# A change to a kernel

A Trainium2 kernel in Tile. Each change is traced through the code before it is run; then its result is given, and at the end why.

## The inputs

From the reference program:

~~~python
D_MODEL = 1024
BATCH = 1
SEQ = 512
DEPTH = 1
ROPE_THETA = 10000.0
NORM_EPS = 1e-6
GN_EPS = 1e-5
RET_HEADS = 4
RET_DK = 64
RET_DV = 128
RET_CHUNK = 128
NSA_HEADS = 8
NSA_KV_HEADS = 2
NSA_DK = 64
NSA_GROUP = NSA_HEADS // NSA_KV_HEADS
CMP_BLOCK = 32
CMP_STRIDE = 16
CMP_HID = 256
SLC_BLOCK = 64
SLC_TOPK = 16
SLC_LOCAL = 2
WINDOW = 512
NSA_QBLOCK = 128
SEL_BIG = 1e9
NEG = -1e30
D_RET = RET_HEADS * RET_DV
D_NSA = NSA_HEADS * NSA_DK
D_MIX = D_RET + D_NSA
RET_QK = RET_HEADS * RET_DK
NSA_KV = NSA_KV_HEADS * NSA_DK
NSA_GATES = 3 * NSA_HEADS
SPLITS = [RET_QK, RET_QK, D_RET, D_RET, D_NSA] + [NSA_KV] * 6 + [NSA_GATES]
IN_COLS = sum(SPLITS)
D_FF = 2816
CONV_WIDTH = 3
kernel_name = 'hybrid_retention_nsa_convffn_sandwich'
_drawn_inputs = setup_inputs
def setup_inputs(seed: int = 0) -> dict:
    key = jax.random.key(seed)
    ks = jax.random.split(key, 20)
    L = DEPTH
    def nrm(k, shape, scale):
        return jax.random.normal(k, shape, jnp.float32) * scale
    def gain(k, shape):
        return 1.0 + 0.02 * jax.random.normal(k, shape, jnp.float32)
    return {
        'x': nrm(ks[0], (BATCH, SEQ, D_MODEL), 1.0),
        'norm_mix_pre': gain(ks[1], (L, D_MODEL)),
        'w_in': nrm(ks[2], (L, D_MODEL, IN_COLS), D_MODEL ** -0.5),
        'ret_gn_w': gain(ks[3], (L, D_RET)),
        'cmp_k_pos': nrm(ks[4], (L, CMP_BLOCK, NSA_DK), 0.02),
        'cmp_k_w1': nrm(ks[5], (L, CMP_BLOCK * NSA_DK, CMP_HID), (CMP_BLOCK * NSA_DK) ** -0.5),
        'cmp_k_w2': nrm(ks[6], (L, CMP_HID, NSA_DK), CMP_HID ** -0.5),
        'cmp_v_pos': nrm(ks[7], (L, CMP_BLOCK, NSA_DK), 0.02),
        'cmp_v_w1': nrm(ks[8], (L, CMP_BLOCK * NSA_DK, CMP_HID), (CMP_BLOCK * NSA_DK) ** -0.5),
        'cmp_v_w2': nrm(ks[9], (L, CMP_HID, NSA_DK), CMP_HID ** -0.5),
        'w_out': nrm(ks[10], (L, D_MIX, D_MODEL), D_MIX ** -0.5),
        'norm_mix_post': gain(ks[11], (L, D_MODEL)),
        'norm_ffn_pre': gain(ks[12], (L, D_MODEL)),
        'ffn_w_up': nrm(ks[13], (L, D_MODEL, 2 * D_FF), D_MODEL ** -0.5),
        'ffn_conv': nrm(ks[14], (L, CONV_WIDTH, 2 * D_FF), CONV_WIDTH ** -0.5),
        'ffn_w_down': nrm(ks[15], (L, D_FF, D_MODEL), D_FF ** -0.5),
        'norm_ffn_post': gain(ks[16], (L, D_MODEL)),
    }
def setup_inputs(seed=0):
    import zlib
    import numpy as np
    out = dict(_drawn_inputs(seed))
    spreads = {}
    factors = {'ret_gn_w': 3.929,
     'cmp_k_pos': 64.0,
     'cmp_v_pos': 6.579,
     'norm_mix_post': 3.439,
     'norm_ffn_pre': 3.483,
     'norm_ffn_post': 17.482}
    for name, (base, spread) in spreads.items():
        noise = np.random.default_rng([zlib.crc32(name.encode()), seed]).standard_normal(out[name].shape)
        drawn = base * np.exp(spread * noise) if base else spread * noise
        out[name] = __import__('jax').numpy.asarray(drawn.astype(out[name].dtype))
    for name, factor in factors.items():
        out[name] = (out[name] * factor).astype(out[name].dtype)
    return out
~~~

## The kernel

This version passes the check below. Parts that the changes do not touch are left out, as marked.

~~~python
from contextlib import ExitStack
import numpy as np
import concourse.bacc as bacc
import concourse.bass as bass
import concourse.tile as tile
from concourse import mybir
F32 = mybir.dt.float32
F32R = mybir.dt.float32r
AF = mybir.ActivationFunctionType
ALU = mybir.AluOpType
AX = mybir.AxisListType
P = 128
D = 1024
S = 512
NT = 4
KT = 8
DFF = 2816
NF = DFF // P
NCMP = 31
NEG = -1e30
RH = 4
LOOKAHEAD = 2
TLS = False
SCALE = "ADAA"
ORDER = (0, 1, 2, 3)
QUANTA = (2, 3, 4, 5)
PRE = 6
def _rope_tables(pos, dim):
    inv = 1.0 / (10000.0 ** (np.arange(0, dim, 2, dtype=np.float32) / np.float32(dim)))
    ang = pos.astype(np.float32)[:, None] * inv.astype(np.float32)[None, :]
    c, s = np.cos(ang).astype(np.float32), np.sin(ang).astype(np.float32)
    return np.concatenate([c, c], 1), np.concatenate([-s, s], 1)
class _Pack:
    def __init__(self):
        self.parts, self.off, self.n = [], {}, 0
    def add(self, name, a):
        a = np.ascontiguousarray(a, dtype=np.float32).reshape(P, -1)
        self.off[name] = (self.n, a.shape[1])
        self.parts.append(a)
        self.n += a.shape[1]
    def array(self):
        return np.ascontiguousarray(np.concatenate(self.parts, 1))
def _constants():
    pk = _Pack()
    pk.add("ident", np.eye(P))
    c, s = _rope_tables(np.arange(S), 64)
    pk.add("C", c.reshape(NT, P, 64).transpose(1, 0, 2))
    pk.add("S", s.reshape(NT, P, 64).transpose(1, 0, 2))
    i = np.arange(P)
# ... lines 50 to 64 left out
    cc, cs = _rope_tables(np.tile(end, 4), 64)
# ... lines 66 to 76 left out
    def kpack(m, n):
        k, c = m.shape
        return np.ascontiguousarray(m.reshape(k // (P * n), n, P, c).transpose(0, 2, 1, 3))
# ... lines 80 to 96 left out
    sm = _Pack()
# ... lines 98 to 107 left out
def _body(ctx, tc, io, out, soff, coff):
    nc = tc.nc
    cp = ctx.enter_context(tc.tile_pool(name="cp", bufs=1))
    st = ctx.enter_context(tc.tile_pool(name="st", bufs=4))
    gp = ctx.enter_context(tc.tile_pool(name="gp", bufs=1))
    pp = ctx.enter_context(tc.tile_pool(name="pp", bufs=1, space=bass.MemoryType.PSUM))
    act, dve, pool, sync = nc.scalar, nc.vector, nc.gpsimd, nc.sync
    class pe:
# ... lines 116 to 118 left out
        def note(i):
            if pe.anchor is not None:
                tc.add_manual_dep(i.ins, pe.anchor, mybir.DependencyInfo(
                    mybir.DependencyClass.NoSync, mybir.DependencyReason.DATA), reason="pace")
                pe.anchor = None
            pe.last = i.ins.name
            return i
        @staticmethod
        def matmul(*a, **k):
            return pe.note(nc.tensor.matmul(*a, **k))
        @staticmethod
        def transpose(*a, **k):
            return pe.note(nc.tensor.transpose(*a, **k))
    cnt = [0]
    def nm(s):
        cnt[0] += 1
        return f"{s}_{cnt[0]}"
    def s4(shape, dt=F32, n="s"):
        return gp.tile(shape, dt, name=nm(n), tag="s4", bufs=18)
    def k8(shape, dt=F32, n="k"):
        return gp.tile(shape, dt, name=nm(n), tag="k8", bufs=5)
    def s2(shape, dt=F32, n="t"):
        return gp.tile(shape, dt, name=nm(n), tag="s2", bufs=9)
    def pt(shape, n="P"):
        return gp.tile(shape, F32, name=nm(n), tag="P", bufs=8)
    def tiny(shape, n="y"):
        return gp.tile(shape, F32, name=nm(n), tag="tiny", bufs=16)
    def acc(n="acc"):
        return pp.tile([P, 512], F32, name=nm(n), tag="acc", bufs=4)
    def mps(n="m"):
        return pp.tile([P, 512], F32, name=nm(n), tag="m", bufs=3)
    def copy(o, i, scale=None):
        if scale is None:
            act.activation(o, i, AF.Copy)
        else:
            act.activation(o, i, AF.Copy, scale=scale)
    def f(ap):
        return ap.bitcast(F32)
    pieces = []
    for nme in ("w_rg", "w_k", "w_v"):
        pieces += [(io[nme][j], (2, io[nme].shape[3])) for j in range(4)]
    for j in range(4):
        pieces += [(io["w_nq"][j], (2, 512)), (io["w1k"][j], (4, 256)), (io["w1v"][j], (4, 256))]
    for nme in ("w_rqk", "w_rv", "wo0", "wo1"):
        pieces += [(io[nme][j], (2, 512)) for j in range(4)]
    pieces += [(io["wup"][i, gv], (KT, P)) for i in range(NF) for gv in range(2)]
    pieces += [(io["wdn"][k], (1, D)) for k in range(NF)]
    ready = []
    taken = [0]
    def lo_pool(i):
        return 24 <= i < 32
    def fetch():
        i = len(ready)
        if i >= len(pieces):
            return
        src, (a, b) = pieces[i]
        raw = st.tile([P, a, b], F32, name=nm("raw"), tag="raw", bufs=2)
        parts = [slice(q, q + 1) for q in range(a)] if i == 0 else [slice(0, a)]
        for q in parts:
            sync.dma_start(raw[:, q], src[:, q])
        wh = st.tile([P, a, b], F32R, name=nm("wh"), tag="wh", bufs=4)
        wl = st.tile([P, a, b], F32R, name=nm("wl"), tag="wl", bufs=4)
        eng = pool if lo_pool(i) else dve
        for q in parts:
            copy(wh[:, q], raw[:, q])
            eng.tensor_tensor(wl[:, q], raw[:, q], f(wh[:, q]), op=ALU.subtract)
        ready.append((wh, wl))
    def nextw():
        i = taken[0]
        taken[0] += 1
        while len(ready) < min(i + 1 + LOOKAHEAD, len(pieces)):
            fetch()
        return ready[i]
    sm = cp.tile([P, io["small"].shape[1]], F32, name="sm")
    act.dma_start(sm, io["small"])
    xh, xl = [], []
    nwo = soff["nw"][0]
    for j in range(4):
        raw = s4([P, 2, S], n="xraw")
        for a in range(2):
            sync.dma_start(raw[:, a, :], io["xT"][j, :, a, :])
        h, l = s4([P, 2, S], F32R, "xh"), s4([P, 2, S], F32R, "xl")
        for a in range(2):
            sc = sm[:, nwo + 2 * j + a:nwo + 2 * j + a + 1]
            copy(h[:, a, :], raw[:, a, :], scale=sc)
            dve.scalar_tensor_tensor(l[:, a, :], raw[:, a, :], sc, f(h[:, a, :]), op0=ALU.mult, op1=ALU.subtract)
        xh.append(h)
        xl.append(l)
        if len(ready) < 4:
            fetch()
    cn = cp.tile([P, io["consts"].shape[1]], F32, name="cn")
    sync.dma_start(cn, io["consts"])
    def C(name):
        o, n = coff[name]
        return cn[:, o:o + n]
    def M(name):
        o, n = soff[name]
        return sm[:, o:o + n]
    ident = C("ident")
    mhalf = cp.tile([P, 8], F32, name="mhalf")
    pool.memset(mhalf, -0.5)
    ropeC = C("C").rearrange("p (t d) -> p t d", t=NT)
    ropeS = C("S").rearrange("p (t d) -> p t d", t=NT)
    gnw = s2([P, 512], n="gnw")
    sync.dma_start(gnw, io["gnw"].to_broadcast([P, 512]))
    def rsqrt(o, var, n):
        pool.tensor_tensor(o, var, mhalf[:, :n], op=ALU.pow)
    ss = cp.tile([P, 4], F32, name="ss")
    rstd = cp.tile([P, 4], F32, name="rstd")
    nrstd = cp.tile([P, 4], F32, name="nrstd")
    ksr = cp.tile([P, 4, RH], F32, name="ksr")
    def input_norm():
        for t in range(NT):
            raw = s4([P, D], n="xnat")
            sync.dma_start(raw, io["x"][t * P:(t + 1) * P, :])
            act.activation(raw, raw, AF.Square, accum_out=ss[:, t:t + 1])
        dve.tensor_scalar(ss, ss, 1.0 / D, 1e-6, op0=ALU.mult, op1=ALU.add)
        rsqrt(rstd, ss, 4)
        dve.tensor_scalar(nrstd, rstd, -1.0, None, op0=ALU.mult)
        dve.tensor_tensor(ksr, rstd.unsqueeze(2).to_broadcast([P, 4, RH]),
                          C("ks").unsqueeze(1).to_broadcast([P, 4, RH]), op=ALU.mult)
    def mm3(o, ah, al, bh, bl, start, stop):
        pe.matmul(o, ah, bh, start=start, stop=False)
        pe.matmul(o, ah, bl, start=False, stop=False)
        pe.matmul(o, al, bh, start=False, stop=stop)
    def chunk(lh, ll, ncols, evac, fine=8):
        n = 0
        accs = [acc() for _ in range(NT)]
        for j in range(4):
            wh, wl = nextw()
            if j < 3:
                order = [(a, t) for a in range(2) for t in range(NT)]
            else:
                order = [(a, t) for t in range(NT) for a in range(2)]
            for a, t in order:
                ts = slice(t * P, (t + 1) * P)
                mm3(accs[t][:, :ncols], lh[j][:, a, ts], ll[j][:, a, ts], wh[:, a, :], wl[:, a, :],
                    j == 0 and a == 0, j == 3 and a == 1)
                n += 1
                if n % fine == 0 and n < 32:
                    yield
                if j == 3 and a == 1:
                    evac(t, accs[t])
        yield
    def rope(o, xr, nh, t, outdup=False, split=None, eng=dve):
        ct = ropeC[:, t, :].unsqueeze(1)
        st_ = ropeS[:, t, :].unsqueeze(1)
        a = s2([P, nh, 64], n="ra")
        b = s2([P, nh, 64], n="rb")
        eng.tensor_tensor(a, xr, ct.to_broadcast([P, nh, 64]), op=ALU.mult)
        eng.tensor_tensor(b[:, :, 0:32], xr[:, :, 32:64], st_[:, :, 0:32].to_broadcast([P, nh, 32]), op=ALU.mult)
# ... lines 270 to 273 left out
        elif split:
            for i, o in enumerate(split):
                eng.tensor_tensor(o.rearrange("p (h d) -> p h d", h=4), a[:, 4 * i:4 * i + 4, :],
                                  b[:, 4 * i:4 * i + 4, :], op=ALU.add)
        else:
            eng.tensor_tensor(o, a, b, op=ALU.add)
    def transpose4(src):
        m = mps("tp").rearrange("p (a b) -> p a b", a=4)
        for q in range(4):
            pe.transpose(m[:, q, :], src(q), ident)
        return m
    G = k8([P, NT, 512], n="G")
    def ev_rg(t, a):
        act.activation(G[:, t, :], a, AF.Silu, scale=rstd[:, t:t + 1])
        pool.tensor_tensor(G[:, t, :], G[:, t, :], gnw, op=ALU.mult)
    KH, KL = k8([P, 4, S], F32R, "KH"), k8([P, 4, S], F32R, "KL")
    TC = [k8([P, 16, 2, 2, 32], F32R, "Tc") for _ in range(2)]
    for kv in range(2):
        pool.memset(f(TC[kv][64:128, :, :, :, 31:32]), 0.0)
    pos = M("pos").rearrange("p (a j) -> p a j", a=2)
    def ev_k(t, a):
        ts = slice(t * P, (t + 1) * P)
        xr = s2([P, 4, 64], n="xr")
        copy(xr, a[:, 0:256].rearrange("p (h d) -> p h d", h=4), scale=rstd[:, t:t + 1])
        kcd = s2([P, 4, 2, 64], n="kcd")
        copy(kcd, a[:, 256:512].rearrange("p (h d) -> p h d", h=4).unsqueeze(2).to_broadcast([P, 4, 2, 64]),
             scale=rstd[:, t:t + 1])
        kd = s2([P, 4, 2, 64], n="kd")
        rope(kd, xr, 4, t, outdup=True)
        m = transpose4(lambda q: kd[:, q, :, :].rearrange("p a d -> p (a d)"))
        copy(KH[:, :, ts], m)
        dve.tensor_tensor(KL[:, :, ts], m, f(KH[:, :, ts]), op=ALU.subtract)
        m = transpose4(lambda q: kcd[:, q, :, :].rearrange("p a d -> p (a d)"))
        U = s2([P, 4, 8, 16], n="U")
        mv = m.rearrange("p (kv g) (n j) -> p kv (g n) j", kv=2, j=16)
# ... lines 309 to 311 left out
        for kv in range(2):
            for half in range(2):
# ... lines 314 to 316 left out
                n1 = 8 * t + 8 - half
                r = slice(64 * half, 64 * half + 64)
                src = U[r, 2 * kv:2 * kv + 2, u0:8, :]
                hi = TC[kv][r, :, 0, :, n0:n1].rearrange("p j g n -> p g n j")
                lo = TC[kv][r, :, 1, :, n0:n1].rearrange("p j g n -> p g n j")
                copy(hi, src)
                dve.tensor_tensor(lo, src, f(hi), op=ALU.subtract)
    VV = [s4([P, 2, 4, 2, 64], F32R, "VV") for _ in range(2)]
    gates = cp.tile([P, NT, 3, 8], F32, name="gates")
    def ev_v(t, a):
        av = a[:, 0:256].rearrange("p (h d) -> p h d", h=4)
        v = VV[t // 2][:, t % 2]
        copy(v[:, :, 0, :], av, scale=rstd[:, t:t + 1])
        dve.scalar_tensor_tensor(v[:, :, 1, :], av, rstd[:, t:t + 1], f(v[:, :, 0, :]), op0=ALU.mult, op1=ALU.subtract)
        g = gates[:, t].rearrange("p a b -> p (a b)")
        act.activation(g, a[:, 256:280], AF.Exp, scale=nrstd[:, t:t + 1])
        dve.tensor_scalar(g, g, 1.0, None, op0=ALU.add)
        dve.reciprocal(g, g)
    TQ = [s4([P, 4, 2, P], F32R, "TQ") for _ in range(NT)]
    def ev_nq(t, a):
        xr = s2([P, 8, 64], n="xr")
        copy(xr, a.rearrange("p (h d) -> p h d", h=8), scale=rstd[:, t:t + 1])
        qn = s2([P, 8, 64], n="qn")
        rope(qn, xr, 8, t)
        m = transpose4(lambda q: qn[:, 2 * q:2 * q + 2, :].rearrange("p a d -> p (a d)"))
        for e in range(2):
            r = slice(64 * e, 64 * e + 64)
            z = slice(64 - 64 * e, 128 - 64 * e)
            copy(TQ[t][r, :, e, :], m[r])
            dve.tensor_tensor(TQ[t][z, :, e, :], m[r], f(TQ[t][r, :, e, :]), op=ALU.subtract)
    KC = cp.tile([P, 2, 64], F32R, name="KC")
    VC = cp.tile([P, 2, 4, 2, 64], F32R, name="VC")
    pool.memset(f(VC), 0.0)
    cacc = []
    def compress_mm(kv, j4):
        if not cacc:
            cacc.extend([pp.tile([P, 512], F32, name=nm("cacc"), tag="pv", bufs=1), mps("cacc")])
        a = cacc[kv]
        wh, wl = nextw()
        for jj in range(4):
            j = 4 * j4 + jj
            lhs = TC[kv][:, j].rearrange("p a g n -> p (a g n)")
            pe.matmul(a[:, :256], lhs, wh[:, jj, :], start=j == 0, stop=False)
            pe.matmul(a[:, :256], lhs, wl[:, jj, :], start=False, stop=j == 15)
    def compress(kv):
# ... lines 362 to 389 left out
        else:
            hT = s2([P, 2, 2, 4, 32], n="hidT")
            for hc in range(2):
                src = m[:, hc * 64:hc * 64 + 64].rearrange("p (g n) -> p g n", g=2)
                dve.tensor_copy(hT[:, hc], src.unsqueeze(2).to_broadcast([P, 2, 4, 32]))
            o = mps("vc")
            for g in range(2):
                for hc in range(2):
# ... lines 398 to 400 left out
            for h in range(4):
                r = slice(32 * h, 32 * h + 32)
                copy(VC[r, :, h, 0, :], ov[r])
                dve.tensor_tensor(VC[r, :, h, 1, :], ov[r], f(VC[r, :, h, 0, :]), op=ALU.subtract)
    y32 = [s4([P, 2, S], n="y32") for _ in range(2)]
    cadd = C("cadd").rearrange("p (t n) -> p t n", t=NT)
    cmul = C("cmul").rearrange("p (t n) -> p t n", t=NT)
    mask = C("mask")
    class Unit:
        def __init__(self, g, qb):
            self.g, self.qb, self.N = g, qb, P * (qb + 1)
            self.qts = [TQ[qb][:, 2 * g + h // 2, h % 2, :] for h in range(4)]
            self.sums, self.rr, self.nmx = tiny([P, 12], "sums"), tiny([P, 12], "rr"), tiny([P, 8], "nmx")
            self.gt = gates[:, qb, :, 4 * g:4 * g + 4]
            self.Ps, self.pv = [None, None], None
        def gate(self, b):
            s = slice(4 * b, 4 * b + 4)
            r = self.rr[:, s]
            dve.tensor_scalar(r, self.sums[:, s], 1e-30, None, op0=ALU.max)
            dve.reciprocal(r, r)
            dve.tensor_tensor(r, r, self.gt[:, b, :], op=ALU.mult)
        def soft(self, b):
            N, Ps = self.N, []
            self.Ps[b] = Ps
            def score(h):
                m = mps("s")
                pe.matmul(m[:, :N], self.qts[h], KH[:, 2 * b + self.g, :N], start=True, stop=False)
                pe.matmul(m[:, :N], self.qts[h], KL[:, 2 * b + self.g, :N], start=False, stop=True)
                p_ = pt([P, N], n="P")
                c = 4 * b + h
                dve.tensor_tensor_reduce(p_, m[:, :N], mask[:, S - N:], scale=-0.125, scalar=3e38, op0=ALU.add,
                                         op1=ALU.min, accum_out=self.nmx[:, c:c + 1])
                act.activation(p_, p_, AF.Exp, bias=self.nmx[:, c:c + 1], scale=-1.0,
                               accum_out=self.sums[:, 4 + c:5 + c])
                Ps.append(p_)
                if h == 3:
                    self.gate(b + 1)
                    for i in range(4):
                        sc = self.rr[:, 4 * (b + 1) + i:4 * (b + 1) + i + 1]
                        if SCALE[i] == "A":
                            copy(Ps[i], Ps[i], scale=sc)
                        else:
                            dve.tensor_scalar(Ps[i], Ps[i], sc, None, op0=ALU.mult)
            return [lambda h=h: score(h) for h in range(4)]
        def out(self, b):
            if self.pv is None:
                self.pv = pp.tile([P, 512], F32, name=nm("pv"), tag="pv", bufs=1)
            Ps, parts = self.Ps[b], {}
            def trans(kb):
                m = transpose4(lambda h: Ps[h][:, kb * P:(kb + 1) * P])
                ph, pl = s2([P, 4, P], F32R, "ph"), s2([P, 4, P], F32R, "pl")
                copy(ph, m)
                dve.tensor_tensor(pl, m, f(ph), op=ALU.subtract)
                parts[kb] = ph, pl
            def pvmm(kb):
                ph, pl = parts[kb]
                v = VV[kb // 2][:, kb % 2, 2 * b + self.g].rearrange("p a d -> p (a d)")
                last = b == 1 and kb == self.qb
                pe.matmul(self.pv, v, ph.rearrange("p a b -> p (a b)"), start=b == 0 and kb == 0, stop=False)
                pe.matmul(self.pv, v, pl.rearrange("p a b -> p (a b)"), start=False, stop=last)
            seq = []
            for kb in range(self.qb + 1):
                seq.append(lambda kb=kb: trans(kb))
                if kb > 0:
                    seq.append(lambda kb=kb: pvmm(kb - 1))
            seq.append(lambda: pvmm(self.qb))
            return seq
        def csoft(self):
# ... lines 469 to 473 left out
            e = gp.tile([P, 4, 32], F32, name=nm("ce"), tag="ce", bufs=2)
# ... lines 475 to 484 left out
        def cout(self):
            m = mps("ct")
            pe.transpose(m[:, 0:P], self.e.rearrange("p h n -> p (h n)"), ident)
            ch = gp.tile([P, P], F32R, name=nm("ch"), tag="ch", bufs=2)
            cl = gp.tile([P, P], F32R, name=nm("cl"), tag="ch", bufs=2)
            copy(ch, m[:, 0:P])
            dve.tensor_tensor(cl, m[:, 0:P], f(ch), op=ALU.subtract)
            for h in range(4):
                vc = VC[:, self.g, h].rearrange("p a d -> p (a d)")
                for c in (ch, cl):
                    pe.matmul(self.pv[:, h * P:(h + 1) * P], vc, c, start=False, stop=False)
        def finish(self):
            g, ts = self.g, slice(self.qb * P, self.qb * P + P)
            lo = s2([64, 512], n="pvl")
            copy(lo, self.pv[64:128, :])
            for q in range(2):
                dve.tensor_tensor(y32[g][64 * q:64 * q + 64, :, ts],
                                  self.pv[0:64, 256 * q:256 * q + 256].rearrange("p (a b) -> p a b", a=2),
                                  lo[:, 256 * q:256 * q + 256].rearrange("p (a b) -> p a b", a=2), op=ALU.add)
    RN, RQ, RK, RV, rets, yns, rdefer = [], [], [], [], [], [], []
    def ret_alloc():
        RQ.append(s4([P, NT, 2, P], n="RQ"))
        RK.append(k8([P, NT, 2, 2, P], n="RK"))
        pool.memset(RK[0][0:64, :, :, 1, :], 0.0)
        pool.memset(RK[0][64:128, :, :, 0, :], 0.0)
        RV.append(k8([P, NT, 512], n="RV"))
        RN.append(s4([P, NT, 256], n="RN"))
    def ev_rqk(t, a):
        xr = s2([P, 8, 64], n="xr")
        copy(xr[:, 0:4, :], a[:, 0:256].rearrange("p (h d) -> p h d", h=4), scale=rstd[:, t:t + 1])
        dve.tensor_tensor(xr[:, 4:8, :], a[:, 256:512].rearrange("p (h d) -> p h d", h=4),
                          ksr[:, t, :].unsqueeze(2).to_broadcast([P, 4, 64]), op=ALU.mult)
        kn, qn = RN[0][:, t, :], s2([P, 256], n="rqn")
        rope(xr, xr, 8, t, split=(qn, kn), eng=pool)
        def later():
            m = transpose4(lambda q: (qn, kn)[q // 2][:, (q % 2) * P:(q % 2 + 1) * P])
            copy(RQ[0][:, t], m[:, 0:2, :])
            for q in range(2):
                r = slice(64 * q, 64 * q + 64)
                copy(RK[0][r, t, :, q, :], m[r, 2:4, :])
        rdefer.append(later)
    def ev_rv(t, a):
        copy(RV[0][:, t, :], a, scale=rstd[:, t:t + 1])
    yh, yl = [], []
    def y_alloc():
        for _ in range(4):
            yh.append(s4([P, 2, S], F32R, "yh"))
            yl.append(s4([P, 2, S], F32R, "yl"))
    ST = cp.tile([P, 2, 2, P], F32, name="ST")
    pool.memset(ST, 0.0)
    gC = C("gC")
    def ret_a(t):
        rq, rk, rv = RQ[0][:, t], RK[0][:, t], RV[0][:, t, :]
        m = mps("rs").rearrange("p (h i) -> p h i", h=4)
        for h in range(4):
            pe.matmul(m[:, h, :], rk[:, h // 2, h % 2, :], rq[:, h // 2, :], start=True, stop=True)
        yield
        sT = s2([P, 4, P], n="sT")
        dve.tensor_tensor(sT, m, C("rmask").unsqueeze(1).to_broadcast([P, 4, P]), op=ALU.mult)
        yield
        o = acc("ro").rearrange("p (h e) -> p h e", h=4)
        for h in range(4):
            pe.matmul(o[:, h, :], sT[:, h, :], rv[:, h * P:(h + 1) * P], start=True, stop=t == 0)
            if t > 0:
                pe.matmul(o[:, h, :], rq[:, h // 2, :], ST[:, h // 2, h % 2, :], start=False, stop=True)
        if t < 3:
            kvp = mps("kv").rearrange("p (a b e) -> p a b e", a=2, b=2)
            for p in range(2):
                pe.matmul(kvp[:, p].rearrange("p b e -> p (b e)"), RN[0][:, t, p * P:(p + 1) * P],
                          rv[:, 256 * p:256 * p + 256], start=True, stop=True)
            for q in range(2):
                r = slice(64 * q, 64 * q + 64)
                if t > 0:
                    dve.tensor_tensor(ST[r, :, q, :], kvp[r, :, q, :], ST[r, :, q, :], op=ALU.add)
                else:
                    dve.tensor_copy(ST[r, :, q, :], kvp[r, :, q, :])
            for p in range(2):
                dve.tensor_scalar(ST[:, p], ST[:, p], gC[:, p:p + 1], None, op0=ALU.mult)
        bs, mv = tiny([P, 4, 6], "bs"), tiny([P, 4, 2], "mv")
        for h in range(4):
            dve.bn_stats(bs[:, h, :], o[:, h, :])
            dve.bn_aggr(mv[:, h, :], bs[:, h, :])
        rs = tiny([P, 4], "rs")
        dve.tensor_tensor(rs, mv[:, :, 1], C("xi2"), op=ALU.mult)
        dve.tensor_scalar(rs, rs, 1e-5, None, op0=ALU.add)
        rsqrt(rs, rs, 4)
        pool.tensor_tensor(rs, rs, C("xi"), op=ALU.mult)
        gv = G[:, t, :].rearrange("p (h e) -> p h e", h=4)
        pool.tensor_tensor(gv, gv, rs.unsqueeze(2).to_broadcast([P, 4, P]), op=ALU.mult)
        rets.append((o, mv, gv))
    def ret_n(t):
        o, mv, gv = rets[t]
        yn = s2([P, 4, P], n="yn")
        yns.append(yn)
        for h in range(4):
            dve.scalar_tensor_tensor(yn[:, h, :], o[:, h, :], mv[:, h, 0:1], gv[:, h, :], op0=ALU.subtract,
                                     op1=ALU.mult)
    def ret_b(t):
        ts = slice(t * P, (t + 1) * P)
        m = transpose4(lambda q: yns[t][:, q, :])
        for p in range(2):
            copy(yh[p][:, :, ts], m[:, 2 * p:2 * p + 2, :])
            dve.tensor_tensor(yl[p][:, :, ts], m[:, 2 * p:2 * p + 2, :], f(yh[p][:, :, ts]), op=ALU.subtract)
    def y_nsa():
        for g in range(2):
            copy(yh[2 + g], y32[g])
            dve.tensor_tensor(yl[2 + g], y32[g], f(yh[2 + g]), op=ALU.subtract)
    def run(gen):
        for _ in gen:
            pass
    g0 = chunk(xh, xl, 512, ev_rg)
    next(g0)
    input_norm()
    run(g0)
    run(chunk(xh, xl, 512, ev_k))
    run(chunk(xh, xl, 280, ev_v))
    gn = chunk(xh, xl, 512, ev_nq)
    for j4 in range(4):
        next(gn)
        compress_mm(0, j4)
        compress_mm(1, j4)
    run(gn)
    ret_alloc()
    def filler():
        yield from chunk(xh, xl, 512, ev_rqk, fine=2)
        for i, _ in enumerate(chunk(xh, xl, 512, ev_rv, fine=2)):
            if rdefer and i % 2 == 1:
                rdefer.pop(0)()
            yield
        y_alloc()
        for i in range(NT + 2):
            if 0 <= i - 2:
                ret_b(i - 2)
            if 0 <= i - 1 < NT:
                ret_n(i - 1)
            if i < NT:
                yield from ret_a(i)
            yield
    fl = filler()
    def weave(seq, n):
        done = 0
        for i, op in enumerate(seq):
            op()
            mark = pe.last
            while done < n * (i + 1) // len(seq):
                pe.anchor = mark
                next(fl, None)
                pe.anchor = None
                done += 1
    def step(cur, prev):
        u, b = cur if cur else (None, 0)
        seq = list(u.soft(b)) if u else []
        if b == 1:
            seq.append(u.csoft)
        if prev is not None:
            w, c = prev
            o = w.out(c)
            if c == 1:
                o.insert(min(2, len(o) - 1), w.cout)
                o.append(w.finish)
            seq += o
        weave(seq, QUANTA[u.qb if u else 3])
    if True:
        for _ in range(PRE):
            next(fl)
        compress(0)
        compress(1)
        prev = None
        for qb in ORDER:
            for g in range(2):
                u = Unit(g, qb)
                for b in range(2):
                    step((u, b), prev)
                    prev = (u, b)
        step(None, prev)
        for _ in fl:
            pass
    y_nsa()
    wpost = s4([P, D], n="wpost")
    sync.dma_start(wpost, io["bcast"][0:1, :].to_broadcast([P, D]))
    wpre = s4([P, D], n="wpre")
    sync.dma_start(wpre, io["bcast"][1:2, :].to_broadcast([P, D]))
    mix = [s4([P, D], n="mix") for _ in range(NT)]
    sm2 = cp.tile([P, NT, 2], F32, name="sm2")
    junk = cp.tile([P, 512], mybir.dt.bfloat16, name="junk")
    def ev_wo0(t, a):
        act.activation(mix[t][:, 0:512], a, AF.Copy)
        act.activation(junk, a, AF.Square, accum_out=sm2[:, t, 0:1])
    run(chunk(yh, yl, 512, ev_wo0))
    w1p = [nextw() for _ in range(4)]
    h2h = [s4([P, 2, S], F32R, "h2h") for _ in range(4)]
    h2l = [s4([P, 2, S], F32R, "h2l") for _ in range(4)]
    x2 = []
    hns = [None] * NT
    def wo1(t):
        ts = slice(t * P, (t + 1) * P)
        a = acc("wo1")
        for j in range(4):
            for b in range(2):
                mm3(a, yh[j][:, b, ts], yl[j][:, b, ts], w1p[j][0][:, b, :], w1p[j][1][:, b, :],
                    j == 0 and b == 0, j == 3 and b == 1)
        act.activation(junk, a, AF.Square, accum_out=sm2[:, t, 1:2])
        r = tiny([P, 4], "r1")
        dve.tensor_tensor(r[:, 0:1], sm2[:, t, 0:1], sm2[:, t, 1:2], op=ALU.add)
        dve.tensor_scalar(r[:, 0:1], r[:, 0:1], 1.0 / D, 1e-6, op0=ALU.mult, op1=ALU.add)
        rsqrt(r[:, 1:2], r[:, 0:1], 1)
        xr = s4([P, D], n="xres")
        sync.dma_start(xr, io["x"][ts, :])
        x2.append(mix[t])
        m0, m1 = mix[t][:, 0:512], mix[t][:, 512:1024]
        dve.scalar_tensor_tensor(m0, m0, r[:, 1:2], wpost[:, 0:512], op0=ALU.mult, op1=ALU.mult)
        dve.scalar_tensor_tensor(m1, a, r[:, 1:2], wpost[:, 512:1024], op0=ALU.mult, op1=ALU.mult)
        dve.tensor_tensor(mix[t], mix[t], xr, op=ALU.add)
        act.activation(xr, mix[t], AF.Square, accum_out=r[:, 2:3])
# ... lines 699 to 702 left out
    def h2(t):
        ts = slice(t * P, (t + 1) * P)
        for q in range(2):
            m = transpose4(lambda k: hns[t][:, (4 * q + k) * P:(4 * q + k + 1) * P])
            for p in range(2):
                j = 2 * q + p
                copy(h2h[j][:, :, ts], m[:, 2 * p:2 * p + 2, :])
                dve.tensor_tensor(h2l[j][:, :, ts], m[:, 2 * p:2 * p + 2, :], f(h2h[j][:, :, ts]), op=ALU.subtract)
    cw = M("cw").rearrange("p (c w) -> p c w", w=3)
    acts = [k8([P, 4, S], n="act") for _ in range(5)]
    acts.append(s4([P, 2, S], n="act"))
    def up(a, w, c0, c1):
        wh, wl = w
        for k in range(KT):
            bh, bl = h2h[k // 2][:, k % 2, c0:c1], h2l[k // 2][:, k % 2, c0:c1]
            pe.matmul(a[:, c0:c1], wh[:, k, :], bh, start=k == 0, stop=False)
            pe.matmul(a[:, c0:c1], wh[:, k, :], bl, start=False, stop=False)
            pe.matmul(a[:, c0:c1], wl[:, k, :], bh, start=False, stop=k == KT - 1)
    def conv(a, i):
        v = s2([P, S], n="v")
        copy(v, a, scale=cw[:, i, 2:3])
        dve.scalar_tensor_tensor(v[:, 1:], a[:, :S - 1], cw[:, i, 1:2], v[:, 1:], op0=ALU.mult, op1=ALU.add)
        dve.scalar_tensor_tensor(v[:, 2:], a[:, :S - 2], cw[:, i, 0:1], v[:, 2:], op0=ALU.mult, op1=ALU.add)
        return v
    def glu(i, ag, av):
        g = conv(ag, i)
        act.activation(g, g, AF.Gelu_apprx_tanh)
        v = conv(av, NF + i)
        dve.tensor_tensor(acts[i // 4][:, i % 4, :], g, v, op=ALU.mult)
# ... lines 732 to 754 left out
    dacc += [[mps("d"), mps("d")], [mps("d"), pp.tile([P, 512], F32, name=nm("d"), tag="pv", bufs=1)]]
    TAIL = 4
    def split_act(k):
        src = acts[k // 4][:, k % 4, :]
        ah, al = s2([P, S], F32R, "ah"), s2([P, S], F32R, "al")
        copy(ah, src)
        dve.tensor_tensor(al, src, f(ah), op=ALU.subtract)
        return ah, al
    def down(t, k, A, W):
        ts = slice(t * P, (t + 1) * P)
        (ah, al), (wh, wl) = A, W
        for c in range(2):
            cs = slice(c * 512, c * 512 + 512)
            mm3(dacc[t][c], ah[:, ts], al[:, ts], wh[:, 0, cs], wl[:, 0, cs], k == 0, k == NF - 1)
    for k in range(NF - TAIL):
        W = nextw()
        A = split_act(k)
        for t in range(NT):
            down(t, k, A, W)
    tail = []
# ... lines 775 to 777 left out
        ts = slice(t * P, (t + 1) * P)
# ... lines 779 to 795 left out
def kernel(**inputs):
    from concourse.bass_utils import run_bass_kernel_spmd
    arrays, soff, coff = _layout(inputs)
    nc = bacc.Bacc("TRN2", target_bir_lowering=False, num_devices=1)
    io = {k: nc.dram_tensor(k, v.shape, F32, kind="ExternalInput").ap() for k, v in arrays.items()}
    out = nc.dram_tensor("out_0_dram", (S, D), F32, kind="ExternalOutput").ap()
    with tile.TileContext(nc, schedule_with_timeline_sim=TLS) as tc, ExitStack() as ctx:
        _body(ctx, tc, io, out, soff, coff)
    r = run_bass_kernel_spmd(nc, [arrays], core_ids=[0])
    return r.results[0]["out_0_dram"].reshape(1, S, D)
~~~

## The check

Each version is built for the chip and then run in the instruction-level simulator with its race detector on. The run must end, and the outputs must be finite and agree with the reference within bounds. A version can fail by a data race, a semaphore race, a deadlock, NaN or inf, wrong values, a read of memory that it has not written, or a refusal by the build. The simulator fills memory that was never written with NaN and refuses most reads of bytes that still belong to an earlier tile. Tile gives a tile its slot at its first write; tiles of one tag take their slots in the order in which the code first writes them, while other ready work may be reordered; a deadlock over slots is found when the kernel is built.

## Change 1, to the kernel above

~~~diff
--- before.py
+++ after.py
@@ -20,10 +20,10 @@
 NEG = -1e30
 RH = 4
 LOOKAHEAD = 2
-TLS = False
+TLS = True
 SCALE = "ADAA"
 ORDER = (0, 1, 2, 3)
-QUANTA = (2, 3, 4, 5)
+QUANTA = (3, 4, 5, 5)
 PRE = 6
 def _rope_tables(pos, dim):
     inv = 1.0 / (10000.0 ** (np.arange(0, dim, 2, dtype=np.float32) / np.float32(dim)))
@@ -138,9 +138,9 @@
     def k8(shape, dt=F32, n="k"):
         return gp.tile(shape, dt, name=nm(n), tag="k8", bufs=5)
     def s2(shape, dt=F32, n="t"):
-        return gp.tile(shape, dt, name=nm(n), tag="s2", bufs=9)
+        return gp.tile(shape, dt, name=nm(n), tag="s2", bufs=10)
     def pt(shape, n="P"):
-        return gp.tile(shape, F32, name=nm(n), tag="P", bufs=8)
+        return gp.tile(shape, F32, name=nm(n), tag="P", bufs=10)
     def tiny(shape, n="y"):
         return gp.tile(shape, F32, name=nm(n), tag="tiny", bufs=16)
     def acc(n="acc"):
@@ -155,12 +155,14 @@
     def f(ap):
         return ap.bitcast(F32)
     pieces = []
-    for nme in ("w_rg", "w_k", "w_v"):
+    for nme in ("w_k", "w_v"):
         pieces += [(io[nme][j], (2, io[nme].shape[3])) for j in range(4)]
     for j in range(4):
         pieces += [(io["w_nq"][j], (2, 512)), (io["w1k"][j], (4, 256)), (io["w1v"][j], (4, 256))]
-    for nme in ("w_rqk", "w_rv", "wo0", "wo1"):
+    for nme in ("w_rqk", "w_rv", "w_rg", "wo0", "wo1"):
         pieces += [(io[nme][j], (2, 512)) for j in range(4)]
+    nwo = len(pieces)
+    wide = set(range(nwo - 4, nwo)) | {nwo + 3}
     pieces += [(io["wup"][i, gv], (KT, P)) for i in range(NF) for gv in range(2)]
     pieces += [(io["wdn"][k], (1, D)) for k in range(NF)]
     ready = []
@@ -176,8 +178,12 @@
         parts = [slice(q, q + 1) for q in range(a)] if i == 0 else [slice(0, a)]
         for q in parts:
             sync.dma_start(raw[:, q], src[:, q])
-        wh = st.tile([P, a, b], F32R, name=nm("wh"), tag="wh", bufs=4)
-        wl = st.tile([P, a, b], F32R, name=nm("wl"), tag="wl", bufs=4)
+        if i in wide:
+            both = k8([P, 2, a, b], F32R, "wb")
+            wh, wl = both[:, 0], both[:, 1]
+        else:
+            wh = st.tile([P, a, b], F32R, name=nm("wh"), tag="wh", bufs=3)
+            wl = st.tile([P, a, b], F32R, name=nm("wl"), tag="wl", bufs=3)
         eng = pool if lo_pool(i) else dve
         for q in parts:
             copy(wh[:, q], raw[:, q])
@@ -192,14 +198,14 @@
     sm = cp.tile([P, io["small"].shape[1]], F32, name="sm")
     act.dma_start(sm, io["small"])
     xh, xl = [], []
-    nwo = soff["nw"][0]
+    nw0 = soff["nw"][0]
     for j in range(4):
         raw = s4([P, 2, S], n="xraw")
         for a in range(2):
             sync.dma_start(raw[:, a, :], io["xT"][j, :, a, :])
         h, l = s4([P, 2, S], F32R, "xh"), s4([P, 2, S], F32R, "xl")
         for a in range(2):
-            sc = sm[:, nwo + 2 * j + a:nwo + 2 * j + a + 1]
+            sc = sm[:, nw0 + 2 * j + a:nw0 + 2 * j + a + 1]
             copy(h[:, a, :], raw[:, a, :], scale=sc)
             dve.scalar_tensor_tensor(l[:, a, :], raw[:, a, :], sc, f(h[:, a, :]), op0=ALU.mult, op1=ALU.subtract)
         xh.append(h)
@@ -219,13 +225,14 @@
     pool.memset(mhalf, -0.5)
     ropeC = C("C").rearrange("p (t d) -> p t d", t=NT)
     ropeS = C("S").rearrange("p (t d) -> p t d", t=NT)
-    gnw = s2([P, 512], n="gnw")
+    gnw = cp.tile([P, 512], F32, name="gnw")
     sync.dma_start(gnw, io["gnw"].to_broadcast([P, 512]))
     def rsqrt(o, var, n):
         pool.tensor_tensor(o, var, mhalf[:, :n], op=ALU.pow)
     ss = cp.tile([P, 4], F32, name="ss")
     rstd = cp.tile([P, 4], F32, name="rstd")
     nrstd = cp.tile([P, 4], F32, name="nrstd")
+    hrstd = cp.tile([P, 4], F32, name="hrstd")
     ksr = cp.tile([P, 4, RH], F32, name="ksr")
     def input_norm():
         for t in range(NT):
@@ -235,22 +242,25 @@
         dve.tensor_scalar(ss, ss, 1.0 / D, 1e-6, op0=ALU.mult, op1=ALU.add)
         rsqrt(rstd, ss, 4)
         dve.tensor_scalar(nrstd, rstd, -1.0, None, op0=ALU.mult)
+        dve.tensor_scalar(hrstd, rstd, 0.5, None, op0=ALU.mult)
         dve.tensor_tensor(ksr, rstd.unsqueeze(2).to_broadcast([P, 4, RH]),
                           C("ks").unsqueeze(1).to_broadcast([P, 4, RH]), op=ALU.mult)
     def mm3(o, ah, al, bh, bl, start, stop):
         pe.matmul(o, ah, bh, start=start, stop=False)
         pe.matmul(o, ah, bl, start=False, stop=False)
         pe.matmul(o, al, bh, start=False, stop=stop)
-    def chunk(lh, ll, ncols, evac, fine=8):
+    def chunk(lh, ll, ncols, evac, fine=8, tail=1):
         n = 0
         accs = [acc() for _ in range(NT)]
-        for j in range(4):
-            wh, wl = nextw()
-            if j < 3:
-                order = [(a, t) for a in range(2) for t in range(NT)]
+        for j in range(5 - tail):
+            if j < 4 - tail:
+                W = {j: nextw()}
+                order = [(j, a, t) for a in range(2) for t in range(NT)]
             else:
-                order = [(a, t) for t in range(NT) for a in range(2)]
-            for a, t in order:
+                W = {q: nextw() for q in range(j, 4)}
+                order = [(q, a, t) for t in range(NT) for q in range(j, 4) for a in range(2)]
+            for j, a, t in order:
+                wh, wl = W[j]
                 ts = slice(t * P, (t + 1) * P)
                 mm3(accs[t][:, :ncols], lh[j][:, a, ts], ll[j][:, a, ts], wh[:, a, :], wl[:, a, :],
                     j == 0 and a == 0, j == 3 and a == 1)
@@ -282,10 +292,14 @@
         for q in range(4):
             pe.transpose(m[:, q, :], src(q), ident)
         return m
-    G = k8([P, NT, 512], n="G")
+    G = []
     def ev_rg(t, a):
-        act.activation(G[:, t, :], a, AF.Silu, scale=rstd[:, t:t + 1])
-        pool.tensor_tensor(G[:, t, :], G[:, t, :], gnw, op=ALU.mult)
+        g = G[0][:, t, :]
+        th = s2([P, 512], n="th")
+        act.activation(th, a, AF.Tanh, scale=hrstd[:, t:t + 1])
+        copy(g, a, scale=hrstd[:, t:t + 1])
+        dve.scalar_tensor_tensor(g, th, 1.0, g, op0=ALU.add, op1=ALU.mult)
+        pool.tensor_tensor(g, g, gnw, op=ALU.mult)
     KH, KL = k8([P, 4, S], F32R, "KH"), k8([P, 4, S], F32R, "KL")
     TC = [k8([P, 16, 2, 2, 32], F32R, "Tc") for _ in range(2)]
     for kv in range(2):
@@ -322,16 +336,15 @@
                 copy(hi, src)
                 dve.tensor_tensor(lo, src, f(hi), op=ALU.subtract)
     VV = [s4([P, 2, 4, 2, 64], F32R, "VV") for _ in range(2)]
-    gates = cp.tile([P, NT, 3, 8], F32, name="gates")
+    igates = cp.tile([P, NT, 3, 8], F32, name="igates")
     def ev_v(t, a):
         av = a[:, 0:256].rearrange("p (h d) -> p h d", h=4)
         v = VV[t // 2][:, t % 2]
         copy(v[:, :, 0, :], av, scale=rstd[:, t:t + 1])
         dve.scalar_tensor_tensor(v[:, :, 1, :], av, rstd[:, t:t + 1], f(v[:, :, 0, :]), op0=ALU.mult, op1=ALU.subtract)
-        g = gates[:, t].rearrange("p a b -> p (a b)")
+        g = igates[:, t].rearrange("p a b -> p (a b)")
         act.activation(g, a[:, 256:280], AF.Exp, scale=nrstd[:, t:t + 1])
         dve.tensor_scalar(g, g, 1.0, None, op0=ALU.add)
-        dve.reciprocal(g, g)
     TQ = [s4([P, 4, 2, P], F32R, "TQ") for _ in range(NT)]
     def ev_nq(t, a):
         xr = s2([P, 8, 64], n="xr")
@@ -411,29 +424,31 @@
             self.g, self.qb, self.N = g, qb, P * (qb + 1)
             self.qts = [TQ[qb][:, 2 * g + h // 2, h % 2, :] for h in range(4)]
             self.sums, self.rr, self.nmx = tiny([P, 12], "sums"), tiny([P, 12], "rr"), tiny([P, 8], "nmx")
-            self.gt = gates[:, qb, :, 4 * g:4 * g + 4]
+            self.gt = igates[:, qb, :, 4 * g:4 * g + 4]
             self.Ps, self.pv = [None, None], None
         def gate(self, b):
             s = slice(4 * b, 4 * b + 4)
             r = self.rr[:, s]
-            dve.tensor_scalar(r, self.sums[:, s], 1e-30, None, op0=ALU.max)
+            dve.scalar_tensor_tensor(r, self.sums[:, s], 1e-30, self.gt[:, b, :], op0=ALU.max, op1=ALU.mult)
             dve.reciprocal(r, r)
-            dve.tensor_tensor(r, r, self.gt[:, b, :], op=ALU.mult)
         def soft(self, b):
             N, Ps = self.N, []
             self.Ps[b] = Ps
-            def score(h):
-                m = mps("s")
-                pe.matmul(m[:, :N], self.qts[h], KH[:, 2 * b + self.g, :N], start=True, stop=False)
-                pe.matmul(m[:, :N], self.qts[h], KL[:, 2 * b + self.g, :N], start=False, stop=True)
-                p_ = pt([P, N], n="P")
-                c = 4 * b + h
-                dve.tensor_tensor_reduce(p_, m[:, :N], mask[:, S - N:], scale=-0.125, scalar=3e38, op0=ALU.add,
-                                         op1=ALU.min, accum_out=self.nmx[:, c:c + 1])
-                act.activation(p_, p_, AF.Exp, bias=self.nmx[:, c:c + 1], scale=-1.0,
-                               accum_out=self.sums[:, 4 + c:5 + c])
-                Ps.append(p_)
-                if h == 3:
+            n = max(1, 512 // N) if N <= 256 else 1
+            def score(h0):
+                m = mps("s")[:, :n * N].rearrange("p (h k) -> p h k", h=n)
+                pg = pt([P, n, N], n="P")
+                for i in range(n):
+                    pe.matmul(m[:, i, :], self.qts[h0 + i], KH[:, 2 * b + self.g, :N], start=True, stop=False)
+                    pe.matmul(m[:, i, :], self.qts[h0 + i], KL[:, 2 * b + self.g, :N], start=False, stop=True)
+                for i in range(n):
+                    c = 4 * b + h0 + i
+                    dve.tensor_tensor_reduce(pg[:, i, :], m[:, i, :], mask[:, S - N:], scale=-0.125, scalar=3e38,
+                                             op0=ALU.add, op1=ALU.min, accum_out=self.nmx[:, c:c + 1])
+                    act.activation(pg[:, i, :], pg[:, i, :], AF.Exp, bias=self.nmx[:, c:c + 1], scale=-1.0,
+                                   accum_out=self.sums[:, 4 + c:5 + c])
+                    Ps.append(pg[:, i, :])
+                if h0 + n == 4:
                     self.gate(b + 1)
                     for i in range(4):
                         sc = self.rr[:, 4 * (b + 1) + i:4 * (b + 1) + i + 1]
@@ -441,7 +456,7 @@
                             copy(Ps[i], Ps[i], scale=sc)
                         else:
                             dve.tensor_scalar(Ps[i], Ps[i], sc, None, op0=ALU.mult)
-            return [lambda h=h: score(h) for h in range(4)]
+            return [lambda h=h: score(h) for h in range(0, 4, n)]
         def out(self, b):
             if self.pv is None:
                 self.pv = pp.tile([P, 512], F32, name=nm("pv"), tag="pv", bufs=1)
@@ -501,6 +516,7 @@
                 dve.tensor_tensor(y32[g][64 * q:64 * q + 64, :, ts],
                                   self.pv[0:64, 256 * q:256 * q + 256].rearrange("p (a b) -> p a b", a=2),
                                   lo[:, 256 * q:256 * q + 256].rearrange("p (a b) -> p a b", a=2), op=ALU.add)
+            y_nsa(g, self.qb)
     RN, RQ, RK, RV, rets, yns, rdefer = [], [], [], [], [], [], []
     def ret_alloc():
         RQ.append(s4([P, NT, 2, P], n="RQ"))
@@ -509,6 +525,7 @@
         pool.memset(RK[0][64:128, :, :, 0, :], 0.0)
         RV.append(k8([P, NT, 512], n="RV"))
         RN.append(s4([P, NT, 256], n="RN"))
+        G.append(k8([P, NT, 512], n="G"))
     def ev_rqk(t, a):
         xr = s2([P, 8, 64], n="xr")
         copy(xr[:, 0:4, :], a[:, 0:256].rearrange("p (h d) -> p h d", h=4), scale=rstd[:, t:t + 1])
@@ -569,7 +586,7 @@
         dve.tensor_scalar(rs, rs, 1e-5, None, op0=ALU.add)
         rsqrt(rs, rs, 4)
         pool.tensor_tensor(rs, rs, C("xi"), op=ALU.mult)
-        gv = G[:, t, :].rearrange("p (h e) -> p h e", h=4)
+        gv = G[0][:, t, :].rearrange("p (h e) -> p h e", h=4)
         pool.tensor_tensor(gv, gv, rs.unsqueeze(2).to_broadcast([P, 4, P]), op=ALU.mult)
         rets.append((o, mv, gv))
     def ret_n(t):
@@ -585,18 +602,21 @@
         for p in range(2):
             copy(yh[p][:, :, ts], m[:, 2 * p:2 * p + 2, :])
             dve.tensor_tensor(yl[p][:, :, ts], m[:, 2 * p:2 * p + 2, :], f(yh[p][:, :, ts]), op=ALU.subtract)
-    def y_nsa():
-        for g in range(2):
-            copy(yh[2 + g], y32[g])
-            dve.tensor_tensor(yl[2 + g], y32[g], f(yh[2 + g]), op=ALU.subtract)
+    early = []
+    def y_nsa(g, qb):
+        if not yh:
+            early.append((g, qb))
+            return
+        ts = slice(qb * P, qb * P + P)
+        copy(yh[2 + g][:, :, ts], y32[g][:, :, ts])
+        dve.tensor_tensor(yl[2 + g][:, :, ts], y32[g][:, :, ts], f(yh[2 + g][:, :, ts]), op=ALU.subtract)
     def run(gen):
         for _ in gen:
             pass
-    g0 = chunk(xh, xl, 512, ev_rg)
+    g0 = chunk(xh, xl, 512, ev_k)
     next(g0)
     input_norm()
     run(g0)
-    run(chunk(xh, xl, 512, ev_k))
     run(chunk(xh, xl, 280, ev_v))
     gn = chunk(xh, xl, 512, ev_nq)
     for j4 in range(4):
@@ -605,13 +625,23 @@
         compress_mm(1, j4)
     run(gn)
     ret_alloc()
+    mix = []
+    sm2 = cp.tile([P, NT, 2], F32, name="sm2")
+    junk = cp.tile([P, 512], mybir.dt.bfloat16, name="junk")
+    def ev_wo0(t, a):
+        mix.append(s4([P, D], n="mix"))
+        copy(mix[t][:, 0:512], a)
+        act.activation(junk, a, AF.Square, accum_out=sm2[:, t, 0:1])
     def filler():
         yield from chunk(xh, xl, 512, ev_rqk, fine=2)
         for i, _ in enumerate(chunk(xh, xl, 512, ev_rv, fine=2)):
             if rdefer and i % 2 == 1:
                 rdefer.pop(0)()
             yield
+        yield from chunk(xh, xl, 512, ev_rg, fine=2)
         y_alloc()
+        for u in early:
+            y_nsa(*u)
         for i in range(NT + 2):
             if 0 <= i - 2:
                 ret_b(i - 2)
@@ -620,7 +650,10 @@
             if i < NT:
                 yield from ret_a(i)
             yield
-    fl = filler()
+        for _ in range(8):
+            next(wo0)
+            yield
+    fl, wo0 = filler(), chunk(yh, yl, 512, ev_wo0, fine=2, tail=2)
     def weave(seq, n):
         done = 0
         for i, op in enumerate(seq):
@@ -657,20 +690,12 @@
                     step((u, b), prev)
                     prev = (u, b)
         step(None, prev)
-        for _ in fl:
-            pass
-    y_nsa()
+        run(fl)
+        run(wo0)
     wpost = s4([P, D], n="wpost")
     sync.dma_start(wpost, io["bcast"][0:1, :].to_broadcast([P, D]))
     wpre = s4([P, D], n="wpre")
     sync.dma_start(wpre, io["bcast"][1:2, :].to_broadcast([P, D]))
-    mix = [s4([P, D], n="mix") for _ in range(NT)]
-    sm2 = cp.tile([P, NT, 2], F32, name="sm2")
-    junk = cp.tile([P, 512], mybir.dt.bfloat16, name="junk")
-    def ev_wo0(t, a):
-        act.activation(mix[t][:, 0:512], a, AF.Copy)
-        act.activation(junk, a, AF.Square, accum_out=sm2[:, t, 0:1])
-    run(chunk(yh, yl, 512, ev_wo0))
     w1p = [nextw() for _ in range(4)]
     h2h = [s4([P, 2, S], F32R, "h2h") for _ in range(4)]
     h2l = [s4([P, 2, S], F32R, "h2l") for _ in range(4)]
~~~

### Trace

1. Hunks in order:
   - `TLS`, `QUANTA`: scheduling and pacing only.
   - `s2` 9→10 and `P` 8→10 buffers.
   - Pieces reordered so `w_rg` follows `w_rv`; `nwo` and `wide` added.
   - Wide pieces become one `k8` tile `[P,2,a,b]`; `wh`/`wl` go from 4 to 3 buffers.
   - `nwo`→`nw0`; `gnw` moves to `cp`; new `hrstd`.
   - `chunk` gains `tail`.
   - `ev_rg` by Tanh; `G` is allocated late.
   - `gates`→`igates`, with the reciprocal merged into `gate`.
   - `score` packs n heads per PSUM bank and per P tile.
   - `y_nsa` per (g, qb), with an `early` list.
   - `mix` allocated in `ev_wo0`; half of the wo0 chunk runs inside the filler.

2. Piece indices. `w_k` is 0-3, `w_v` 4-7, the nq/w1k/w1v triples 8-19, `w_rqk` 20-23, `w_rv` 24-27, `w_rg` 28-31, wo0 32-35, wo1 36-39, so `nwo` = 40 and `wide` = {36..39, 43}. Consumption is ev_k, ev_v, nq with `compress_mm`, ev_rqk, ev_rv, ev_rg, wo0, `w1p`: the same order. `lo_pool` 24-31 now means rv and rg; the Pool subtract reads and writes SBUF only, which is legal.

3. `chunk` by hand. With tail=1: j=0,1,2 take one piece each; at j=3, W={3: nextw()} and the order is t-major, as before. With tail=2: `range(3)`; j=0,1 single; at j=2, W holds pieces 34 and 35. The inner `for j, a, t` rebinds j, but the outer loop resets it and `order` is already a list. Start fires at j=0,a=0; stop and evac at j=3,a=1. For nq, `next(gn)` stops at n=8, 16, 24 and the closing yield, so each nq piece is followed by its w1k and w1v. Closed.

4. Do three `wh` buffers suffice? In steady state `nextw(i)` fetches through i+2, needing i, i+1, i+2 live; i-1 was read earlier in the code. At wo0's tail, 34 and 35 are in `st`, while 36 and 37 go to `k8`. The start differs: `if len(ready) < 4: fetch()` runs four times before any matmul, so piece 3's `wh` waits for piece 0's slot, whose readers are later in the code. Is that a cycle? Piece 0's readers are the eight j=0 triples of `g0`, needing `xh[0]`, `xl[0]`, piece 0 and four free acc banks. None needs piece 3. A slot is taken at first write and other ready work may pass a blocked write, so those matmuls run, piece 0 is released and piece 3 proceeds. `raw` (2 buffers) is not held by this either: piece 3's raw needs only piece 1's copy and subtract. It costs time, with no cycle.

5. `k8`, five slots. KH, KL, TC0, TC1 and RK (memset in `ret_alloc`) fill them. RV is first written in `ev_rv` and G in `ev_rg`, both after the last `compress_mm` read of TC. The five are then KH, KL, RK, RV, G. Can a wide piece be asked for while KH is still needed? Piece 36 is fetched by `nextw(34)`. The filler makes eight `next(wo0)` calls; with fine=2 the eighth stops at n=16, the end of j=1, before `nextw(34)`. The rest is `run(wo0)`, after every unit and `run(fl)`. So 36-39 follow every read of KH, KL, RK, RV and G. Each wide tile is 2·1024·4 = 8 KiB, the slot size. Piece 43 is the fifth; `acts` come after and wait on wo1. The left-out lines 732-754 decide how early the up weights are taken; in the printed lines 40-42 have the three `st` slots and 43 its own.

6. `s4`, 18 slots. In the unit phase: xh/xl 8, VV 2, TQ 4, y32 2, RN, RQ = 18. `y_alloc` follows the rg chunk, the last reader of xh/xl, so the eight y tiles can take those slots. `mix` is first written in the tail of `run(wo0)`, when VV, TQ, RQ, RN and y32 are finished: 8+4, then wpost and wpre make 14.

7. PSUM. `ro` tiles end at `ret_n(3)`, before wo0 takes four acc banks. Those stay held through the remaining units, which use only `m` and `pv`. The next acc user is after `run(wo0)`. No slot cycle.

8. y data. A `finish` before `y_alloc` records (g, qb); `y_alloc` and the `early` loop run in one filler call, so no unit falls between. Later finishes write directly. wo0 j=0,1 reads yh[0], yh[1], filled by `ret_b` up to i=5, before the eight calls. j=2,3 reads yh[2], yh[3] only in `run(wo0)`, after all eight finishes. The generator holds the lists themselves, so the late append is seen.

9. `score`. N=128: n=4; N=256: n=2; otherwise 1; n·N is at most 512, one bank. Does a later `start=True` harm an earlier slice? The Trainium skill's PSUM page says first_mm clears bits, not data, over the bank; each head finishes both its matmuls before the next starts. Matmuls write in issue order, and the Vector reads follow the semaphores Tile inserts. `h0 + n == 4` is reached once, with four entries in `Ps`, each a `[P,N]` view. Two P generations need at most 8 of 10 slots.

10. `gate`: 1/(max(sum,1e-30)·(1+e^-z)) equals sigmoid/sum. An empty sum gives at most 1e30, finite, and igates is at least 1. Every `igates` slice is written by `ev_v`. Lines 469-473 and 475-484 of `csoft` are left out.

11. `ev_rg`: with z = rstd·a, (tanh(z/2)+1)·z/2 is silu(z). `hrstd` is written in `input_norm`, long before. Vector and ScalarE read PSUM legally; the Pool op sees only SBUF `g` and `gnw`, and `gnw` is loaded by DMA.

12. `s2`, ten slots. The rqk evacs fall on filler calls 14 to 16, in qb=0 steps, with at most three older `qn` plus xr, a, b, qn = 7. Afterwards the deferred `qn` plus four ph/pl stay within 10. Later, two `yn`, `sT` and four ph/pl make 7. Closed.

13. Space. `wh`/`wl` give back 8 KiB; `s2` +2, `P` +4, `gnw` +2 KiB. Net is `hrstd` alone, 16 bytes before padding. The total cannot be formed because the constants are left out.

14. Weighing. The riskiest new access is the first write of piece 3's `wh` with three buffers; it closes because piece 0's matmuls depend on nothing behind it. Next is the wide tile in `k8`, closed by `for _ in range(8): next(wo0)` ending before `nextw(34)`. The algebra and the orders hold. The forecast is a pass, with residual risk in slot order under the new scheduler setting.

Verdict before the run: it passes the check (chance of passing: 83 in 100).

### Result

The version passed the check.

## Why change 1 passed

A near version read memory that it had not written, or went out of bounds:

~~~text
RuntimeError: Attempt to read data for sbuf tensor yh_418_2114 (id: 334) accessed memory that's potentially conflicting with
  - xh_2_72 (line 137, 
~~~

From that version to this one:

~~~diff
--- before.py
+++ after.py
@@ -651,6 +651,8 @@
                 yield from ret_a(i)
             yield
-        yield from chunk(yh, yl, 512, ev_wo0, fine=2, tail=2)
-    fl = filler()
+        for _ in range(8):
+            next(wo0)
+            yield
+    fl, wo0 = filler(), chunk(yh, yl, 512, ev_wo0, fine=2, tail=2)
     def weave(seq, n):
         done = 0
@@ -689,6 +691,6 @@
                     prev = (u, b)
         step(None, prev)
-        for _ in fl:
-            pass
+        run(fl)
+        run(wo0)
     wpost = s4([P, D], n="wpost")
     sync.dma_start(wpost, io["bcast"][0:1, :].to_broadcast([P, D]))
~~~

It holds because no wo0 matmul reads `yh[2]` or `yh[3]` until all eight `finish` calls have stood in the code. `for _ in range(8): next(wo0)` with fine=2 stops at n=16, the end of j=1. The `tail=2` pieces then run in `run(wo0)`, after `step(None, prev)`.

The near version put the whole chunk in the filler. Counting its calls: PRE is 6, three chunks give 48 yields and retention 14, so call 63 starts wo0 and call 71 starts its tail. The unit steps use 4·(3+4+5+5)=68 calls, reaching 74, and the last step takes calls 75 to 79. That step has ten ops, with `finish` tenth, and a filler call after every second op. Call 78, after the eighth, therefore emits t=3, q=3: a read of `yh[3]` columns 384 to 511 before `y_nsa(1, 3)` writes them.

Those bytes still belonged to an earlier tile in a reused s4 slot. The message names the pair, `yh_418_2114` against `xh_2_72`; that the former is `yh[3]` is likely. The deciding rule, from the check's text, is that such a read is refused; Tile itself draws a read's dependency on a write only if that write is already in the code.

On a chip. No chip run of this version is shown, and a pass in the simulator leaves that open.

The trace in hindsight. The forecast was right. Step 8 decided it: "j=2,3 reads yh[2], yh[3] only in `run(wo0)`, after all eight finishes", resting on step 5's count of n=16, which recounts correctly.



Step 14, though, ranked piece 3's `wh` slot and the `k8` tiles as riskiest; the near run points instead at the read in step 8, whose boundary was stated without being ranked. The pass settles, for the build and simulator, step 4's three-buffer question, step 5's `k8` order with the unseen up-projection code, and step 14's doubt about the scheduler setting. Steps 5, 10 and 13 rested in part on left-out lines, and said so.

To carry over. When work is interleaved through a generator driven by call quotas, count the calls to see whether any read is emitted before the code that writes its slice; here one call out of 79 was enough to break it.
